# A change to a kernel

A Trainium2 kernel in raw Bass. Each change is traced through the code before it is run; then its result is given, and at the end why.

## The inputs

From the reference program:

~~~python
D_MODEL = 1024
BATCH = 1
SEQ = 512
DEPTH = 1
DEC_BATCH = 8
DEC_SEQ = 4
PAST_LEN = 1024
PAGE_SIZE = 128
NSA_HEADS = 8
NSA_KV = 2
HEAD_DIM = 64
NSA_GROUP = NSA_HEADS // NSA_KV
NSA_W = NSA_HEADS * HEAD_DIM
CMP_STRIDE = 16
CMP_LEN = 2 * CMP_STRIDE
CMP_HID = 128
SEL_BLK = 64
SEL_TOPK = 16
WINDOW = 512
Q_BLOCK = 64
ROPE_THETA = 500000.0
ROPE_DIM = HEAD_DIM // 4
HG_HEADS = 4
HG_DK = 128
HG_DV = 128
HG_W = HG_HEADS * HG_DV
HG_CHUNK = 32
MIX_W = NSA_W + HG_W
MEM_LEN = 256
CA_HEADS = 4
CA_HD = D_MODEL // CA_HEADS
FFN_HID = -(-8 * D_MODEL // (3 * 256)) * 256
IN_SIZES = [NSA_W, 3 * NSA_HEADS] + [NSA_KV * HEAD_DIM] * 6 + [HG_W] * 4
N_IN = sum(IN_SIZES)
EPS = 1e-6
FORCE_SCORE = 1e4
NEG = -1e30
kernel_name = "hymba_nsa_hgrn2_decoder_step"
~~~

The reference program's inputs, by name, type and shape:

~~~text
x_prompt: float32 [1, 512, 1024]
x_sample: float32 [8, 4, 1024]
cache_cmp_k: float32 [1, 80, 128, 2, 64]
cache_cmp_v: float32 [1, 80, 128, 2, 64]
cache_sel_k: float32 [1, 80, 128, 2, 64]
cache_sel_v: float32 [1, 80, 128, 2, 64]
cache_win_k: float32 [1, 8, 512, 2, 64]
cache_win_v: float32 [1, 8, 512, 2, 64]
state_hgrn: float32 [1, 8, 4, 128, 128]
cache_mem_k: float32 [1, 8, 256, 4, 256]
cache_mem_v: float32 [1, 8, 256, 4, 256]
page_table: int32 [8, 8]
mem_prompt: float32 [1, 256, 1024]
norm_mix: float32 [1, 1024]
w_in: float32 [1, 1024, 3352]
cmp_pe_k: float32 [1, 32, 64]
cmp_w1_k: float32 [1, 2048, 128]
cmp_w2_k: float32 [1, 128, 64]
cmp_pe_v: float32 [1, 32, 64]
cmp_w1_v: float32 [1, 2048, 128]
cmp_w2_v: float32 [1, 128, 64]
nsa_out_norm: float32 [1, 512]
hg_lb_logits: float32 [2, 512]
hg_out_norm: float32 [1, 512]
w_out: float32 [1, 1024, 1024]
norm_ca: float32 [1, 1024]
norm_mem: float32 [1, 1024]
ca_wq: float32 [1, 1024, 1024]
ca_wk: float32 [1, 1024, 1024]
ca_wv: float32 [1, 1024, 1024]
ca_wo: float32 [1, 1024, 1024]
norm_ffn: float32 [1, 1024]
ffn_w_gate: float32 [1, 1024, 2816]
ffn_w_up: float32 [1, 1024, 2816]
ffn_w_down: float32 [1, 2816, 1024]
final_norm: float32 [1024]
~~~

## The kernel

This version passes the check below. Parts that the changes do not touch are left out, as marked.

~~~python
from contextlib import ExitStack
import numpy as np
import concourse.bass as bass
from concourse import mybir
F32 = mybir.dt.float32
F32R = mybir.dt.float32r
I32 = mybir.dt.int32
ALU = mybir.AluOpType
ACT = mybir.ActivationFunctionType
AX = mybir.AxisListType.X
P = 128
DM = 1024
KT = DM // P
SEQ = 512
DB, DS = 8, 4
NSMP = DB * DS
TOK = SEQ + NSMP
HALF = TOK // 2
QT = SEQ // P
PAST, PAGE = 1024, 128
NPAGE = PAST // PAGE
PROWS = P // NPAGE
NH, NG, HD = 8, 2, 64
NR = NH // NG
GW = NG * HD
NSAW = NH * HD
STR = 16
SELB = 64
WIN = 512
CHID = 128
HH, HK = 4, 128
MEM = 256
CH, CD = 4, 256
FFN = 2816
FT = FFN // P
EPS = 1e-6
NEG = -1e30
SCALE = HD ** -0.5
CSCALE = CD ** -0.5
CSEG = PAST // STR
NCB = CSEG - 1
PSEG = SEQ // STR
NPB = PSEG - 1
C_Q, C_G, C_CK, C_SK, C_WK, C_HQ, C_HF, C_HI, C_HG = 0, 512, 536, 792, 1048, 1304, 1816, 2328, 2840
LEVELS = [0, 1, 2, 4, 8, 16, 32, 64]
WRING, WSLOT = 2, KT * 256
ARENA = 28100
RAWS, XKS = 4, 4
ROWV = 88
V_MIX, V_CA, V_MEM, V_FFN, V_FIN, V_NSA, V_HG, V_LB, V_PEK, V_PEV = 0, 8, 16, 24, 32, 40, 44, 48, 56, 72
def constants():
    f = np.float32
    rows = np.arange(P)
    parts = {}
    parts["ident"] = np.eye(P)
    parts["causal"] = np.where(rows[None, :] <= rows[:, None], 0.0, NEG)
    t = np.arange(QT)[None, :, None] * P + rows[:, None, None]
    ok = (np.arange(NPB) * STR + 2 * STR - 1)[None, None, :] <= t
    parts["cadd"] = np.where(ok, 0.0, NEG).reshape(P, -1)
    parts["cmul"] = ok.astype(f).reshape(P, -1)
    s, u = rows[:, None], rows[None, :]
    def level(s, u, L):
        if L == 0:
            return s == u
        return (s // (2 * L) == u // (2 * L)) & (s % (2 * L) < L) & (u % (2 * L) >= L)
    parts["hmask"] = np.concatenate([level(s, u[:, rows % (2 * L) >= L] if L else u, L) for L in LEVELS], 1)
    reset = np.ones(TOK)
    reset[0:SEQ:P] = 0
    reset[SEQ::DS] = 0
    parts["reset"] = np.tile(reset, (P, 1))
    pos = np.concatenate([np.arange(SEQ), PAST + np.tile(np.arange(DS), 32)]).reshape(QT + 1, P).T
    inv = f(500000.0) ** (-np.arange(8, dtype=f) / f(8))
    ang = pos.astype(f)[:, :, None] * inv
    parts["rope"] = np.concatenate([np.cos(ang), np.sin(ang)], -1).reshape(P, -1)
    b4, t4 = rows // 32, rows % 4
    kb, kt = np.arange(NSMP) // DS, np.arange(NSMP) % DS
    for r in range(2):
        new = (kb[None, :] == 4 * r + b4[:, None]) & (kt[None, :] <= t4[:, None])
        parts[f"snew{r}"] = np.where(new, 0.0, NEG)
    parts["swin"] = np.where(np.arange(4)[None, :] > t4[:, None], 0.0, NEG)
    grp = b4 * 8 + (rows % 32 // 16) * 4 + t4
    parts["gsum"] = grp[:, None] == grp[None, :]
    parts["jidx"] = np.tile(np.arange(16), (P, 1))
    parts["isg"] = np.stack([rows % 32 // 16 == 0, rows % 32 // 16 == 1], 1)
    parts["page_row"] = rows[:, None] % PROWS
    parts["bsel"] = (rows[:, None] // DS == np.arange(DB)[None, :])
    at, cols = {}, []
    n = 0
    for k, v in parts.items():
        at[k] = (n, v.shape[1])
        n += v.shape[1]
        cols.append(v.astype(f))
    return at, np.ascontiguousarray(np.concatenate(cols, 1), dtype=f)
CLOADS = [("k", 0, 0), ("k", 2, 1), ("k", 4, 2), ("k", 6, 3), ("k", 1, 4), ("k", 3, 5), ("k", 5, 0), ("k", 7, 1),
          ("v", 0, 2), ("v", 2, 3), ("v", 4, 4), ("v", 6, 5), ("v", 1, 0), ("v", 3, 1), ("v", 5, 2), ("v", 7, 3)]
SMS_AT, IMP_AT = 22, 27
CGROUPS = [(0, 2), (0, 0), (0, 1), (1, 2), (1, 0), (1, 1)]
def group_tiles(kv, g4):
    return [8] if g4 == 2 else [4 * g4 + j for j in range(4)]
def plan():
    ring, last, chunks = [], {}, []
    splits, free, signalled = [], [], [0]
    def item(*n):
        ring.append(n)
    def chunk(*n):
        chunks.append(n)
    def used(*n):
        last[n] = len(ring) - 1
    def half(*n, key=None):
        if key is None:
            signalled[0] += 1
        splits.append(n)
        free.append(("item", key) if key else ("signal", signalled[0]))
    def by_feature(c, n):
        chunk(c, n)
        for m in range(2):
            item(c, 2 * n + m)
            half(c, n, m, key=(c, 2 * n + m))
    for k in range(KT):
        item("xT", k)
    item("vec")
    for k in range(KT):
        item("xn", k)
    for c in ("cmp", "sel", "win", "gate", "q0", "q1"):
        chunk(c)
        item(c, "p")
        if c != "gate":
            item(c, "s")
            half(c, 0)
            half(c, 1, key=(c, "s"))
        else:
            half(c, 0, key=(c, "p"))
        if c == "q0":
            item("gateT")
    for s in range(2):
        item("kT", s)
    for rot in range(2):
        for r in range(NR):
            item("qT", rot, r)
    for kv in range(2):
        chunk("w1", kv)
    def tiles(x):
        for n in group_tiles(*CGROUPS[x]):
            item("xk", CGROUPS[x][0], n)
    for x in range(3):
        tiles(x)
    item("kvc", 0, 2)
    tiles(3)
    tiles(4)
    item("kvc", 0, 0)
    used("w1", 0)
    item("pcs")
    item("kvc", 0, 1)
    tiles(5)
    item("kvc", 1, 2)
    item("kvc", 1, 0)
    used("w1", 1)
    units = [(i, r, s) for i in range(QT) for r in range(NR) for s in range(2)]
# ... lines 159 to 170 stand in the diff
    def sample_keys(rd):
        item("wkT", rd, 0)
        item("wkT", rd, 1)
        item("Sw", rd)
        item("sPT", rd, 0)
        item("sPT", rd, 1)
    for b in range(4):
        item("skT", 0, b)
    sample_keys(0)
    for b in range(4):
        item("skT", 1, b)
    sample_keys(1)
    for c in ("hf", "hq"):
        for n in range(2):
            by_feature(c, n)
            if (c, n) == ("hf", 0):
                item("nsum")
            if (c, n) == ("hq", 0):
                item("nT")
    item("A", 0, 0)
    item("A", 0, 1)
    for n, c in enumerate(("hi0", "hi1")):
        chunk(c)
        item(c, "p")
        item(c, "s")
        half(c, 0)
        half(c, 1, key=(c, "s"))
        item("A", n + 1)
    for m in range(HH):
        if m % 2 == 0:
            chunk("hg", m // 2)
        item("hg", m)
        half("hg", m // 2, m % 2, key=("hg", m))
        item("A", m + 3)
    item("A", 7)
    for h in range(HH):
        item("klT", h)
    item("dS", 0)
    item("dS", 1)
    item("o", 0)
    for h in range(HH):
        if h + 1 < HH:
            item("o", h + 1)
        item("osum", h)
    for n in range(2):
        item("mT", n)
    for n in range(4):
        by_feature("wout", n)
    for c in ("wk", "wv"):
        for n in range(4):
            chunk(c, n)
            item(c, n)
            half(c, n, 0)
            half(c, n, 1, key=(c, n))
            if c == "wk" and n == 0:
                item("sum", 1)
    for n in range(2):
        item("mkT", n)
    def keys(*steps):
        for x in steps:
            for u in range(2):
                item("cx", x, u)
    for n in range(4):
        by_feature("wq", n)
        if n in (1, 2):
            keys(n - 1)
    item("cS", 0)
    item("cS", 1)
    keys(2, 3)
    item("cPT", 0)
    item("cO", 0)
    item("cS", 2)
    item("cPT", 1)
    item("cO", 1)
    keys(4)
    item("cS", 3)
    keys(5, 6, 7)
    item("cPT", 2)
    item("cO", 2)
    item("csPT")
    item("cPT", 3)
    item("cO", 3)
    item("csO")
# ... lines 254 to 270 left out
    for rd in range(2):
# ... lines 272 to 275 left out
    return ({n: i for i, n in enumerate(ring)}, {n: i for i, n in enumerate(hold)}, last,
            {n: i for i, n in enumerate(chunks)}, {n: i for i, n in enumerate(splits)}, free,
            {n: i for i, n in enumerate(raws)}, units)
# ... lines 279 to 283 left out
def build(nc, a, out, cat):
    ring, hold, chunk_last, chunks, splits, split_free, raws, units = plan()
    ctx = ExitStack()
    with ctx:
# ... lines 288 to 424 left out
        imp, eqj, mn = small[:, 80:96], small[:, 112:128], small[:, 128:130]
# ... lines 426 to 461 left out
        def raw_free(e, name):
# ... lines 463 to 467 left out
            elif kind == "sk":
                full(e, ("skT", 0, b))
            elif rd == 0:
# ... lines 471 to 509 left out
        def full(e, key):
            e.wait_ge(psum_full, ring[key] + 1)
# ... lines 512 to 519 left out
        def _(pe):
# ... lines 521 to 700 left out
                evac(pe, ("qT", 1, NR - 1))
                evac(pe, ("qT", 1, NR - 2))
                evac(pe, ("qT", 1, NR - 3))
                evac(pe, ("kvc", 0, 2))
                ps = open_item(("pcs",))
                for r in range(NR):
                    for i in range(QT):
                        for g in range(NG):
                            at = g * 512 + (r * QT + i) * NPB
                            last = mm(ps[:, at:at + NPB], qT[g * HD:(g + 1) * HD, r, i * P:(i + 1) * P],
                                      kcT[g * HD:(g + 1) * HD, 8, 0:NPB], start=True, stop=True)
                last.then_inc(psum_full, 1)
            pe.wait_ge(sem("w2_in"), 32)
            for _ in cmp_tiles(0):
                pass
            cmp_hidden(0, cmp_tiles(1), 2)
            cmp_hidden(1, cmp_tiles(2), 2)
            cmp_out(0, 2)
            cmp_hidden(2, cmp_tiles(3, 4), 3)
            cmp_out(0, 0)
            cmp_hidden(3)
            compressed_scores()
            cmp_out(0, 1)
            cmp_hidden(4, cmp_tiles(5), 2)
            cmp_out(1, 2)
            cmp_hidden(5)
            cmp_out(1, 0)
            def score(n):
                i, r, s = units[n]
                ps = open_item(("S", n))
                for g in range(NG):
                    rows = slice(g * HD, (g + 1) * HD)
                    last = mm(ps[:, g * 512:g * 512 + (i + 1) * P], qrT[rows, r, i * P:(i + 1) * P],
                              kT[rows, s, 0:(i + 1) * P], start=True, stop=True)
                last.then_inc(psum_full, 1)
            def probs_t(n):
                i = units[n][0]
                ps = open_item(("PT", n))
                pe.wait_ge(sem("probs_scaled"), n + 1)
                for g in range(NG):
                    for k in range(i + 1):
                        at = (g * (i + 1) + k) * P
                        last = tr(ps[:, at:at + P], Pb[:, n % 2, g * 512 + k * P:g * 512 + (k + 1) * P], ident)
                last.then_inc(psum_full, 1)
            def weigh(n):
                i, r, s = units[n]
                if r == 0 and s == 0:
                    pe.wait_ge(hold_free, hold[("o", i)] - (1 if i else 0))
                    evac(pe, ("PTc", i))
                evac(pe, ("PT", n))
                at = i % 2 * 512 + r * P
                if s == 0:
                    for g in range(NG):
                        hh = g * NR + r
                        mm(HOLD[g * HD:(g + 1) * HD, at:at + P], vc[0:NPB, 8, g * HD:(g + 1) * HD],
                           PTc[0:NPB, i % 2, hh * P:(hh + 1) * P], start=True, stop=False)
                for k in range(i + 1):
                    for g in range(NG):
                        pt = (g * (i + 1) + k) * P
                        last = mm(HOLD[g * HD:(g + 1) * HD, at:at + P], vtok[:, k, s, g * HD:(g + 1) * HD],
                                  PTb[:, n % 2, pt:pt + P], start=False, stop=(s == 1 and k == i))
                if r == NR - 1 and s:
                    last.then_inc(hold_full, 1)
            def sample_compressed(rd):
                if rd == 0:
                    pe.wait_ge(sem("q_diag"), 2)
                    evac(pe, ("kvc", 0, 0))
                    evac(pe, ("kvc", 0, 1))
                qd = [qbd[:, k, rd * P:(rd + 1) * P] for k in range(2)]
                ps = open_item(("sms", rd))
                for b in range(4):
                    mm(ps[32 * b:32 * b + 32, 0:NCB], qd[0][:, 32 * b:32 * b + 32], kcT[:, 4 * rd + b, :],
                       start=True, stop=True)
                for s in range(2):
                    last = mm(ps[:, 64 + 32 * s:96 + 32 * s], qd[1], kT[:, s, SEQ:TOK], start=True, stop=True)
                last.then_inc(psum_full, 1)
            def sample_importance(rd):
                ps = open_item(("imp", rd))
                pe.wait_ge(sem("smp_cmp"), rd + 1)
                mm(ps[:, 0:64], cst("gsum"), cPn[rd], start=True, stop=True).then_inc(psum_full, 1)
# ... lines 781 to 786 stand in the diff
                    ps = open_item(("PTc", i))
                    pe.wait_ge(sem("cmp_probs"), 1)
                    for hh in range(NH):
                        last = tr(ps[0:NPB, hh * P:(hh + 1) * P],
# ... lines 791 to 798 stand in the diff
                if n:
                    weigh(n - 1)
            weigh(len(units) - 1)
            def selected_keys_t(rd, b):
                s, c = raw_count(("sk", rd, b))
                pe.wait_ge(s, c)
                ps = open_item(("skT", rd, b))
                for j in range(8):
                    last = tr(ps[:, j * P:(j + 1) * P], KV[b][:, j * P:(j + 1) * P], ident)
                last.then_inc(psum_full, 1)
            def window_keys_t(rd, p):
                ps = open_item(("wkT", rd, p))
                for x in range(2):
                    b = 2 * p + x
                    pe.wait_ge(wkv_in[b], 16 * (rd + 1))
                    for j in range(4):
                        last = tr(ps[:, (4 * x + j) * P:(4 * x + j + 1) * P], WKV[b][:, j * P:(j + 1) * P], ident)
                last.then_inc(psum_full, 1)
            def selected_scores(rd):
                open_hold(("Ss", rd))
                for b in range(4):
                    evac(pe, ("skT", rd, b))
                for c in range(2):
                    for b in range(4):
                        rows = slice(32 * b, 32 * b + 32)
                        last = mm(HOLD[rows, c * 512:(c + 1) * 512], qbd[:, 1, rd * P + 32 * b:rd * P + 32 * b + 32],
                                  XK[b][:, c * 512:(c + 1) * 512], start=True, stop=True)
                last.then_inc(hold_full, 1)
            def window_scores(rd):
                ps = open_item(("Sw", rd))
                for p in range(2):
                    evac(pe, ("wkT", rd, p))
                for b in range(4):
                    last = mm(ps[32 * b:32 * b + 32, 0:512], qbd[:, 1, rd * P + 32 * b:rd * P + 32 * b + 32],
                              XK[b // 2][:, b % 2 * 512:b % 2 * 512 + 512], start=True, stop=True)
                last.then_inc(psum_full, 1)
            def sample_probs_t(rd):
                ps = open_item(("sPT", rd, 0))
                pe.wait_ge(sem("smp_sel"), rd + 1)
                for j in range(8):
                    last = tr(ps[:, j * P:(j + 1) * P], sS[:, j * P:(j + 1) * P], ident)
                last.then_inc(psum_full, 1)
                ps = open_item(("sPT", rd, 1))
                pe.wait_ge(sem("smp_win"), rd + 1)
                tr(ps[0:32, 0:P], sS[:, 1024:1056], ident)
                tr(ps[0:32, P:2 * P], wS[:, 512:544], ident)
                tr(ps[0:NCB, 2 * P:3 * P], cPn[rd][:, 0:NCB], ident)
                for j in range(4):
                    last = tr(ps[:, (3 + j) * P:(4 + j) * P], wS[:, j * P:(j + 1) * P], ident)
                last.then_inc(psum_full, 1)
            def sample_out(b, br):
                return HOLD[32 * b:32 * b + 32, br * P:(br + 1) * P]
            def fresh_values(br):
                for b in range(4):
                    mm(sample_out(b, br), mPT[0:32, (br - 1) * P + 32 * b:(br - 1) * P + 32 * b + 32],
                       vtok[0:32, QT, br - 1, :], start=True, stop=False)
            def selected_values(rd):
                evac(pe, ("sPT", rd, 0))
                evac(pe, ("sPT", rd, 1))
                open_hold(("PV", rd))
                fresh_values(1)
                for b in range(4):
                    s, c = raw_count(("sv", rd, b))
                    pe.wait_ge(s, c)
                for j in range(8):
                    for b in range(4):
                        last = mm(sample_out(b, 1), sPT[:, j * P + 32 * b:j * P + 32 * b + 32],
                                  KV[RAWS + b][:, j * P:(j + 1) * P], start=False, stop=(j == 7))
                last.then_inc(sem("values_used"), 1)
            def window_values(rd):
                for b in range(4):
                    mm(sample_out(b, 0), mPT[0:NCB, 2 * P + 32 * b:2 * P + 32 * b + 32], vc[0:NCB, 4 * rd + b, :],
                       start=True, stop=True)
                fresh_values(2)
                for b in range(4):
                    pe.wait_ge(wkv_in[RAWS + b], 16 * (rd + 1))
                for j in range(4):
                    for b in range(4):
                        last = mm(sample_out(b, 2), mPT[:, 384 + j * P + 32 * b:384 + j * P + 32 * b + 32],
                                  WKV[RAWS + b][:, j * P:(j + 1) * P], start=False, stop=(j == 3))
                last.then_inc(hold_full, 1)
            for b in range(4):
                selected_keys_t(0, b)
# ... lines 882 to 1211 left out
        def _(act):
# ... lines 1213 to 1303 left out
                    fn(gates[0:NSMP, QT, :], slot(key)[0:NSMP, QT * 24:(QT + 1) * 24], EXP,
                       scale=-1.0).then_inc(freed(key), 1)
            for s in range(2):
                copy_out(("kT", s), kT[:, s, :], slot(("kT", s))[:, 0:TOK])
            for rot in range(2):
                for r in range(NR):
                    copy_out(("qT", rot, r), (qrT if rot else qT)[:, r, :], slot(("qT", rot, r))[:, 0:TOK])
            def gelu_exp(x):
                act.wait_ge(sem("gelu_in"), x + 1)
                w = 504 if CGROUPS[x][1] < 2 else 2 * NPB
                step(fn(HT[:, 0:w], HT[:, 0:w], EXP, scale=-2 * 0.7978845608028654))
                sigmoid(HT[:, 0:w], sem("gelu_sigmoid"))
            def cmp_result(kv, g4):
                key = ("kvc", kv, g4)
                cnt, nb = (4, NCB) if g4 < 2 else (1, NPB)
                if kv == 0:
                    copy_out(key, kcT[:, 4 * g4:4 * g4 + cnt, 0:nb],
                             slot(key)[:, 0:cnt * nb].rearrange("p (b n) -> p b n", b=cnt))
                else:
                    copy_out(key, vc[0:nb, 4 * g4:4 * g4 + cnt, :],
                             slot(key)[0:nb, 0:cnt * GW].rearrange("p (b n) -> p b n", b=cnt))
            def cmp_rows(x, j):
                kv, g4 = CGROUPS[x]
                rows = P if g4 < 2 else SEQ // 8
                key = ("xk", kv, group_tiles(kv, g4)[j])
                full(act, key)
                if g4 < 2:
                    dst = block_rows(x).rearrange("p (m b g s) -> p m b g s", m=4, b=4, g=NG)[:, :, j]
                else:
                    dst = block_rows(x).rearrange("p (m g s) -> p m g s", m=4, g=3)
                from_ = slot(key)[:, 0:8 * rows].rearrange("p (m a s) -> p m a s", m=4, a=2)
                for g in range(NG):
                    for e in range(2):
                        ins = fn(dst[e * HD:(e + 1) * HD, :, g, :], from_[g * HD:(g + 1) * HD, :, e, :], COPY)
                        if g and e:
                            ins.then_inc(freed(key), 1)
                        else:
                            step(ins)
            cmp_rows(0, 0)
            for j in range(4):
                cmp_rows(1, j)
            act.wait_ge(sem("t_stored"), 1)
            for j in range(4):
                cmp_rows(2, j)
                if j == 0:
                    gelu_exp(0)
            cmp_result(0, 2)
            cmp_rows(3, 0)
            for j in range(4):
                if j == 1:
                    gelu_exp(1)
                cmp_rows(4, j)
            cmp_result(0, 0)
            gelu_exp(2)
            act.wait_ge(sem("pcs_in"), 1)
            fn(cP, cP, EXP, scale=SCALE).then_inc(sem("pcs_exp"), 1)
            cmp_result(0, 1)
            for j in range(4):
                cmp_rows(5, j)
                if j == 0:
                    gelu_exp(3)
            cmp_result(1, 2)
            gelu_exp(4)
            cmp_result(1, 0)
            gelu_exp(5)
            cmp_result(1, 1)
            split_to(splits[("hf", 0, 1)])
            def exps(n):
                i, r, s = units[n]
                act.wait_ge(sem("row_max"), n + 1)
                ps, L = slot(("S", n)), (i + 1) * P
                for g in range(NG):
                    at, x = (g * NR + r) * 3 + 1 + s, 2 * (n % 2) + g
                    ins = fn(Pb[:, n % 2, g * 512:g * 512 + L], ps[:, g * 512:g * 512 + L], EXP,
                             bias=snm[:, x:x + 1], scale=SCALE, accum_out=DEN[:, i, at:at + 1])
                    if g:
                        ins.then_inc(freed(("S", n)), 1)
                    else:
                        step(ins)
            exps(0)
# ... lines 1384 to 1396 stand in the diff
                           accum_out=sden[rd][:, 0:1]).then_inc(sem("smp_cmp_exp"), 1)
            def sample_exps(rd):
                act.wait_ge(sem("smp_sel_in"), rd + 1)
                fn(sS, sS, EXP, bias=snm1[rd][:, 1:2], scale=SCALE,
                   accum_out=sden[rd][:, 1:2]).then_inc(sem("smp_sel"), 1)
                act.wait_ge(sem("smp_win_in"), rd + 1)
                fn(wS, wS, EXP, bias=snm1[rd][:, 2:3], scale=SCALE,
                   accum_out=sden[rd][:, 2:3]).then_inc(sem("smp_win"), 1)
            def sample_probs(rd):
                copy_out(("sPT", rd, 0), sPT, slot(("sPT", rd, 0))[:, :])
                key = ("sPT", rd, 1)
                full(act, key)
                step(fn(mPT[0:32, 0:2 * P], slot(key)[0:32, 0:2 * P], COPY))
                step(fn(mPT[0:NCB, 2 * P:3 * P], slot(key)[0:NCB, 2 * P:3 * P], COPY))
                fn(mPT[:, 384:896], slot(key)[:, 384:896], COPY).then_inc(freed(key), 1)
            def keys_in(kind, rd, x):
                if kind == "skT" and rd:
                    act.wait_ge(psum_full, ring[("Sw", 0)] + 1)
                elif kind == "wkT":
                    act.wait_ge(hold_full, hold[("Ss", rd)] + 1)
                copy_out((kind, rd, x), XK[x], slot((kind, rd, x))[:, :])
            keys_in("skT", 0, 0)
            keys_in("skT", 0, 1)
            keys_in("wkT", 0, 0)
            keys_in("wkT", 0, 1)
            sample_exps(0)
            sample_probs(0)
            keys_in("skT", 1, 0)
            keys_in("skT", 1, 1)
            keys_in("wkT", 1, 0)
            keys_in("wkT", 1, 1)
            sample_exps(1)
            sample_probs(1)
            act.wait_ge(hold_free, hold[("o", QT - 1)] + 1)
            fn(SQN.rearrange("p (r t) -> p r t", r=NR), ONT[:, :, 0:SEQ], ACT.Square).then_inc(sem("nsa_squares"), 1)
            split_to(splits[("hf", 1, 0)])
            act.wait_ge(sem("smp_o"), 2)
            def forget(h):
                key = ("hf", h)
                full(act, key)
                fn(two(hK[:, h, :]), halves(slot(key)), EXP, scale=-1.0).then_inc(freed(key), 1)
                split_to(splits[("hf", 0, 0)] + h + 2)
                evac(act, key)
                sigmoid(hK[:, h, :], sem("forget_sigmoid"))
            forget(0)
            act.wait_ge(sem("lb_in"), 1)
            fn(lb, lb, EXP).then_inc(sem("lb_exp"), 1)
            rsqrt(RSTD[:, 0:SEQ], MEAN[:, 0:SEQ])
            forget(1)
            forget(2)
            forget(3)
            act.wait_ge(sem("smp_o_in"), 16)
            fn(Pb[0:NSMP, 0, 0:NSAW], osmp, ACT.Square, accum_out=ss[0:NSMP, QT:QT + 1]).then_inc(sem("smp_squares"), 1)
            rsqrt(rs5[0:NSMP, QT:QT + 1], sm5[0:NSMP, QT:QT + 1])
            act.sem_inc(sem("act_phase"), 1)
            for h in range(HH):
                copy_out(("hq", h), two(hQ[:, h, :]), halves(slot(("hq", h))))
                split_to(splits[("hq", 0, 0)] + h + 2)
            for n in range(2):
                kp, ks_ = (f"hi{n}", "p"), (f"hi{n}", "s")
                cs = slice(n * 256, (n + 1) * 256)
                x = splits[(f"hi{n}", 0)]
                split_to(x + 2)
                copy_out(kp, hi[:, 0:QT, cs], p4(slot(kp)))
                split_to(x + 3)
                copy_out(ks_, hi[0:NSMP, QT, cs], slot(ks_)[0:NSMP, 0:256])
            act.wait_ge(sem("forget_used"), 1)
            for h in range(HH):
                key = ("hg", h)
                full(act, key)
                step(fn(two(hG[:, h, :]), halves(slot(key)), EXP, scale=-1.0))
                fn(two(hF[:, h, :]), halves(slot(key)), COPY).then_inc(freed(key), 1)
                split_to(splits[("hg", 0, 0)] + h + 2)
                evac(act, key)
                sigmoid(hG[:, h, :], sem("gate_sigmoid"))
            def mixed_hi(k):
                fn(OPH[:, k, :], MX[:, k, :] if k >= 4 else ONT[:, k, :], COPY).then_inc(sem("mixed_hi"), 1)
            act.wait_ge(sem("nsa_ready"), 1)
            for f in range(4):
                mixed_hi(f)
            act.wait_ge(sem("mixed"), 4)
# ... lines 1478 to 1630 left out
        def _(dve):
# ... lines 1632 to 1773 left out
            gelu(0)
            pe_column(1)
            gelu(1)
            gelu(2)
            key = ("pcs",)
            dve.wait_ge(sem("t_stored"), 1)
            full(dve, key)
            c4 = cP.rearrange("p (g r n) -> p g r n", g=NG, r=NR)
            ps4 = slot(key)[:, :].rearrange("p (g n) -> p g n", g=2)[:, :, 0:496].rearrange("p g (r n) -> p g r n", r=NR)
            for g in range(NG):
                ins = tt_(c4[:, g], ps4[:, g], bc(cst("cadd"), 1, NR), ALU.add)
                if g:
                    ins.then_inc(freed(key), 1)
                    evac(dve, key)
                else:
                    step(ins)
            c3 = cP.rearrange("p (h n) -> p h n", n=NPB)
            step(v.tensor_reduce(pmx, c3, AX, ALU.max))
            tt_(c3, c3, bc(pmx, 2, NPB), ALU.subtract).then_inc(sem("pcs_in"), 1)
            dve.wait_ge(sem("pcs_exp"), 1)
            step(tt_(cP.rearrange("p (h n) -> p h n", h=NH), cP.rearrange("p (h n) -> p h n", h=NH),
                     bc(cst("cmul"), 1, NH), ALU.mult))
            den = DEN.rearrange("p i (h b) -> p h i b", b=3)[:, :, :, 0]
            step(v.tensor_reduce(den, cP.rearrange("p (h i n) -> p h i n", h=NH, i=QT), AX, ALU.add))
            step(ts(den, den, 1e-20, None, ALU.max))
            share = pmx.rearrange("p (h i) -> p h i", h=NH)
            step(v.reciprocal(share, den))
            step(tt_(share, share, gates[:, 0:QT, :].rearrange("p i (h b) -> p h i b", b=3)[:, :, :, 0], ALU.mult))
            tt_(c3, c3, bc(pmx, 2, NPB), ALU.mult).then_inc(sem("cmp_probs"), 1)
            dve.wait_ge(sem("cmp_probs"), 1)
            for n in range(3, 6):
                gelu(n)
            def row_max(n):
                i = units[n][0]
                key = ("S", n)
                full(dve, key)
                s2 = slot(key)[:, :].rearrange("p (s n) -> p s n", s=2)
                diag = s2[:, :, i * P:(i + 1) * P]
                step(tt_(diag, diag, bc(cst("causal"), 1, 2), ALU.add))
                mx = smx[:, 2 * (n % 2):2 * (n % 2) + 2]
                step(v.tensor_reduce(mx, s2[:, :, 0:(i + 1) * P], AX, ALU.max))
                if n >= 2:
                    evac(dve, ("S", n - 2))
                ts(snm[:, 2 * (n % 2):2 * (n % 2) + 2], mx, -SCALE, None, ALU.mult).then_inc(sem("row_max"), 1)
            def probs_scaled(n):
                i, r, s = units[n]
                evac(dve, ("S", n))
                x = rc[:, 2 * (n % 2):2 * (n % 2) + 2]
                step(v.reciprocal(x, DEN[:, i, :].rearrange("p (g n) -> p g n", g=NG)[:, :, 3 * r + 1 + s]))
                for g in range(NG):
                    p, at = Pb[:, n % 2, g * 512:g * 512 + (i + 1) * P], (g * NR + r) * 3 + 1 + s
                    ins = ts(p, p, x[:, g:g + 1], gates[:, i, at:at + 1], ALU.mult, ALU.mult)
                ins.then_inc(sem("probs_scaled"), 1)
            def rows_out(i):
                dve.wait_ge(hold_full, hold[("o", i)] + 1)
                cp(ONT[:, :, i * P:(i + 1) * P],
                   HOLD[:, i % 2 * 512:(i % 2 + 1) * 512].rearrange("p (r t) -> p r t", r=NR)).then_inc(hold_free, 1)
            def sample_max(rd):
                key = ("sms", rd)
                full(dve, key)
                ps = slot(key)
                step(cp(cS[rd][:, 0:NCB], ps[:, 0:NCB]))
                step(v.memset(cPn[rd], 0.0))
                tt_(fresh[rd].rearrange("p (s n) -> p s n", s=2), ps[:, 64:128].rearrange("p (s n) -> p s n", s=2),
                    bc(cst(f"snew{rd}"), 1, 2), ALU.add).then_inc(freed(key), 1)
                evac(dve, key)
                step(v.tensor_reduce(smx1[rd][:, 0:1], cS[rd][:, 0:NCB], AX, ALU.max))
                ts(snm1[rd][:, 0:1], smx1[rd][:, 0:1], -SCALE, None, ALU.mult).then_inc(sem("smp_cmp_in"), 1)
            def sample_scaled(rd):
                dve.wait_ge(sem("smp_cmp_exp"), rd + 1)
                step(v.reciprocal(coef[rd][:, 0:1], sden[rd][:, 0:1]))
                ts(cPn[rd], cPn[rd], coef[rd][:, 0:1], None, ALU.mult).then_inc(sem("smp_cmp"), 1)
            def sample_dropped(rd):
                key = ("imp", rd)
                full(dve, key)
                v.tensor_reduce(imp, slot(key)[:, 0:64].rearrange("p (j c) -> p j c", c=4), AX,
                                ALU.add).then_inc(freed(key), 1)
                evac(dve, key)
                step(v.tensor_reduce(mn[:, 0:1], imp[:, 1:15], AX, ALU.min))
                step(stt(eqj[:, 0:14], imp[:, 1:15], mn[:, 0:1], cst("jidx")[:, 1:15], ALU.is_le, ALU.mult))
# ... lines 1854 to 1874 stand in the diff
                key = (kind, rd, x)
                full(dve, key)
                if rd:
                    dve.wait_ge(psum_full, ring[("Sw", 0)] + 1)
                cp(XK[x], slot(key)[:, :]).then_inc(freed(key), 1)
            def sample_scores(rd):
                step(cp(sS[:, 1024:1056], fresh[rd][:, 0:32]))
                step(cp(wS[:, 512:544], fresh[rd][:, 32:64]))
                dve.wait_ge(hold_full, hold[("Ss", rd)] + 1)
                for q in range(2):
                    ins = tt_(sS[:, q * 512:(q + 1) * 512].rearrange("p (j k e) -> p j k e", j=4, k=16),
                              HOLD[:, q * 512:(q + 1) * 512].rearrange("p (j k e) -> p j k e", j=4, k=16),
                              bc(drop[rd], 2, 8).unsqueeze(1).broadcast_to([P, 4, 16, 8]), ALU.add)
                    if q:
                        ins.then_inc(hold_free, 1)
                        dve.wait_ge(hold_free, hold[("Ss", rd)] + 1)
                    else:
                        step(ins)
                step(v.tensor_reduce(smx1[rd][:, 1:2], sS, AX, ALU.max))
                ts(snm1[rd][:, 1:2], smx1[rd][:, 1:2], -SCALE, None, ALU.mult).then_inc(sem("smp_sel_in"), 1)
                key = ("Sw", rd)
                full(dve, key)
                cp(wS[:, 0:512], slot(key)[:, 0:512]).then_inc(freed(key), 1)
                evac(dve, key)
                w0 = wS[:, 0:512].rearrange("p (j n) -> p j n", j=4)[:, :, 0]
                step(tt_(w0, w0, cst("swin"), ALU.add))
                step(v.tensor_reduce(smx1[rd][:, 2:3], wS, AX, ALU.max))
                ts(snm1[rd][:, 2:3], smx1[rd][:, 2:3], -SCALE, None, ALU.mult).then_inc(sem("smp_win_in"), 1)
            def sample_mixed(rd):
                c = coef[rd]
                dve.wait_ge(sem("smp_sel"), rd + 1)
                dve.wait_ge(sem("smp_win"), rd + 1)
                dve.wait_ge(sem("gsmp_in"), 16 * 8)
                step(v.reciprocal(c[:, 1:3], sden[rd][:, 1:3]))
                step(tt_(c[:, 1:3], c[:, 1:3], gsmp[:, rd, 1:3], ALU.mult))
                step(cp(c[:, 0:1], gsmp[:, rd, 0:1]))
                dve.wait_ge(hold_full, hold[("PV", rd)] + 1)
                acc = oacc[:, 0:384].rearrange("p (b d) -> p b d", b=3)
                tt_(acc, HOLD[:, 0:384].rearrange("p (b d) -> p b d", b=3), bc(c[:, 0:3], 2, P),
                    ALU.mult).then_inc(hold_free, 1)
            def sample_rows(rd):
                acc = oacc[:, 0:384].rearrange("p (b d) -> p b d", b=3)
                dve.wait_ge(hold_free, hold[("PV", rd)] + 1)
                o2, o3 = oacc[:, 384:512], oacc[:, 512:576]
                step(v.tensor_reduce(o2, acc.rearrange("p b d -> p d b"), AX, ALU.add))
                step(ts(o2[:, 0:HD], o2[:, 0:HD], cst("isg")[:, 0:1], None, ALU.mult))
                if rd:
                    dve.wait_ge(sem("smp_o_out0"), 16 * 4)
                stt(o3, o2[:, HD:P], cst("isg")[:, 1:2], o2[:, 0:HD], ALU.mult, ALU.add).then_inc(sem("smp_o"), 1)
            keys_in("skT", 0, 2)
            keys_in("skT", 0, 3)
            sample_scores(0)
            sample_mixed(0)
            keys_in("skT", 1, 2)
            keys_in("skT", 1, 3)
            sample_rows(0)
            sample_scores(1)
            sample_mixed(1)
            sample_rows(1)
            dve.wait_ge(sem("nsa_squares"), 1)
            step(tt_(SQN[:, 0:1024], SQN[:, 0:1024], SQN[:, 1024:2048], ALU.add))
            tt_(SQN[:, 0:SEQ], SQN[:, 0:SEQ], SQN[:, SEQ:2 * SEQ], ALU.add).then_inc(sem("nsa_sum"), 1)
            step(tt_(lb, GV[:, V_LB + 4:V_LB + 8], GV[:, V_LB:V_LB + 4], ALU.subtract))
            dve.sem_inc(sem("lb_in"), 1)
            dve.wait_ge(sem("lb_exp"), 1)
            step(ts(lb, lb, 1.0, None, ALU.add))
            step(v.reciprocal(lb, lb))
            step(ts(lb1, lb, -1.0, 1.0, ALU.mult, ALU.add))
            step(ts(lbn, lb1, -1.0, None, ALU.mult))
            for h in range(HH):
                dve.wait_ge(sem("forget_sigmoid"), h + 1)
                K, F = hK[:, h, :], hF[:, h, :]
                step(ts(F, K, lb1[:, h:h + 1], lb[:, h:h + 1], ALU.mult, ALU.add))
                step(ts(K, K, lbn[:, h:h + 1], lb1[:, h:h + 1], ALU.mult, ALU.add))
                if h == 0:
                    inverse_rms(("nsum",), SEQ, NSAW, SQN[:, 1024:1024 + SEQ])
                    for r in range(NR):
                        step(stt(ONT[:, r, 0:SEQ], ONT[:, r, 0:SEQ], GV[:, V_NSA + r:V_NSA + r + 1], RSTD[:, 0:SEQ],
                                 ALU.mult, ALU.mult))
            dve.sem_inc(sem("keys_ready"), 1)
# ... lines 1955 to 2240 left out
        def _(pool):
# ... lines 2242 to 2311 left out
            full(pool, ("S", 8))
            gather(4)
            full(pool, ("S", 16))
# ... lines 2315 to 2547 left out
~~~

## The check

Each version is built for the chip and then run in the instruction-level simulator with its race detector on. The run must end, and the outputs must be finite and agree with the reference within bounds. A version can fail by a data race, a semaphore race, a deadlock, NaN or inf, wrong values, a read of memory that it has not written, or a refusal by the build. The simulator fills memory that was never written with NaN and refuses most reads of bytes that still belong to an earlier tile.

## Change 1, to the kernel above

~~~diff
--- before.py
+++ after.py
@@ -159,12 +159,13 @@
     item("S", 0)
     item("kvc", 1, 1)
     item("S", 1)
+    item("S", 2)
     for n in range(len(units)):
         if n % 8 == 0:
             item("PTc", n // 8)
         item("PT", n)
-        if n + 2 < len(units):
-            item("S", n + 2)
+        if n + 3 < len(units):
+            item("S", n + 3)
         for rd in range(2):
             if n in (SMS_AT, IMP_AT):
                 item("sms" if n == SMS_AT else "imp", rd)
@@ -781,6 +782,7 @@
             score(0)
             cmp_out(1, 1)
             score(1)
+            score(2)
             for n in range(len(units)):
                 i = units[n][0]
                 if n % 8 == 0:
@@ -791,8 +793,8 @@
                                   cP[:, (hh * QT + i) * NPB:(hh * QT + i + 1) * NPB], ident)
                     last.then_inc(psum_full, 1)
                 probs_t(n)
-                if n + 2 < len(units):
-                    score(n + 2)
+                if n + 3 < len(units):
+                    score(n + 3)
                 if n in (SMS_AT, IMP_AT):
                     for rd in range(2):
                         sample_compressed(rd) if n == SMS_AT else sample_importance(rd)
@@ -1384,13 +1386,14 @@
             exps(1)
             for n in range(len(units)):
                 i = units[n][0]
+                if n + 2 < len(units):
+                    full(act, ("PT", n))
+                    exps(n + 2)
                 if n % 8 == 0:
                     copy_out(("PTc", i), PTc[0:NPB, i % 2, :], slot(("PTc", i))[0:NPB, :])
                 w = 2 * (i + 1) * P
                 copy_out(("PT", n), PTb[:, n % 2, 0:w], slot(("PT", n))[:, 0:w])
-                if n + 2 < len(units):
-                    exps(n + 2)
-                if n == SMS_AT:
+                if n == SMS_AT + 1:
                     for rd in range(2):
                         act.wait_ge(sem("smp_cmp_in"), rd + 1)
                         fn(cPn[rd][:, 0:NCB], cS[rd][:, 0:NCB], EXP, bias=snm1[rd][:, 0:1], scale=SCALE,
@@ -1854,21 +1857,18 @@
                 step(v.tensor_reduce(mn[:, 1:2], eqj[:, 0:14], AX, ALU.max))
                 step(ts(drop[rd], cst("jidx"), mn[:, 1:2], NEG, ALU.is_equal, ALU.mult))
             row_max(0)
-            row_max(1)
-            probs_scaled(0)
             for n in range(len(units)):
                 if n + 1 < len(units):
-                    probs_scaled(n + 1)
-                if n + 2 < len(units):
-                    row_max(n + 2)
-                if n and n % 8 == 0:
+                    row_max(n + 1)
+                probs_scaled(n)
+                if n > 1 and n % 8 == 1:
                     rows_out(n // 8 - 1)
                 for rd in range(2):
-                    if n == SMS_AT:
+                    if n == SMS_AT + 1:
                         sample_max(rd)
-                    elif n == SMS_AT + 2:
+                    elif n == SMS_AT + 3:
                         sample_scaled(rd)
-                    elif n == IMP_AT:
+                    elif n == IMP_AT + 1:
                         sample_dropped(rd)
             rows_out(QT - 1)
             def keys_in(kind, rd, x):
~~~

### Trace

1. Hunks, in order.
   - Plan (159): adds `item("S", 2)` before the loop, and the loop lists `S n+3` instead of `S n+2`. Ring indices and PSUM slots shift.
   - PE (782): adds `score(2)` before the loop.
   - PE (793): `score(n + 3)` replaces `score(n + 2)`. It writes a ring slot and increments `psum_full`.
   - ACT (1384): `exps(n + 2)` moves ahead of the `PTc` and `PT n` copies, behind a new `full(act, ("PT", n))`. The sample exponential moves to n == 23. Touches `Pb`, `DEN`, `PTb`, `PTc`.
   - DVE (1857): the loop becomes `row_max(n + 1)`, then `probs_scaled(n)`. `rows_out` moves to n % 8 == 1, and the sample steps move to n = 23, 25 and 28. Touches `smx`, `snm`, `rc`, `Pb`, `HOLD`.

2. Does PE fill items in ring order? `full` waits for `psum_full >= ring[key] + 1`, so one mismatch would shift every wait. The plan gives S0, kvc(1,1), S1, S2, PTc0, PT0, S3, PT1, S4. PE runs score(0), cmp_out(1,1), score(1), score(2), then PTc0, probs_t(0), score(3), probs_t(1), score(4). At n = 22 both give PT22, S25, sms0, sms1. At n = 29 both skip the score. The orders agree.

3. How many ring slots exist? The slot allocation lines are left out, but the sizes bound the count. PSUM has 8 banks of 512 fp32 per partition. `HOLD` is used over 1024 columns (`i % 2 * 512`, `c * 512`), which is two banks. A ring slot is read as `slot(key)[:, :]` rearranged into 2 x 512 in `row_max`, and `PT` at i = 3 fills `w = 2*4*128 = 1024` columns, two banks again. Six banks remain, so at most three such slots can exist. Item x therefore opens only after item x-3 is evacuated. `open_item` itself is not printed, but its slot cannot be rewritten safely before that evacuation.

4. Does the start hang? Number S0=0, kvc=1, S1=2, S2=3, PTc0=4, PT0=5, S3=6, PT1=7, S4=8.
   - S2 needs S0 freed, by exps(0) after row_max(0).
   - PTc0 needs kvc(1,1) freed, by `cmp_result(1, 1)`.
   - PT0 needs S1 freed, by exps(1). DVE has run row_max(1) at n=0. PT0 also needs probs_scaled(0), next on DVE.
   - S3 needs S2 freed, by exps(2). ACT n=0 waits for PT0, which precedes S3 on PE, and row_max(2) opens DVE n=1.
   - PT1 needs the PTc0 copy, which follows exps(2) on ACT.
   All of these progress.

5. Is `Pb` overwritten early? exps(n+2) writes `Pb[:, n % 2]`, which probs_t(n) transposes. The new `full(act, ("PT", n))` is met only by the last transpose's increment; matmuls complete in program order by the Trainium skill's TensorE page. DVE's scaling of that half came before PE's `probs_scaled` wait. This is ordered.

6. Is `snm` overwritten while ACT reads it? row_max(n+1) writes the pair last read by exps(n-1). `if n >= 2: evac(dve, ("S", n - 2))` waits for exactly that S, and DVE n=1 with row_max(2) waits for S0. `rc` stays on DVE. `PTb[n % 2]` was read by weigh(n-2), which PE issues in its iteration n-1, before probs_t(n), so `full(PT n)` covers it.

7. Middle trip, n = 8, with the extra PTc. Items run S9, PT7, S10, PTc1, PT8, S11.
   - PTc1 needs S9 freed, and exps(9) waited for only PT7.
   - PT8 needs the copy of PT7, at ACT n=7 after exps(9).
   - S11 needs S10 freed: exps(10) waits for PT8, already issued, and row_max(10) at the head of DVE n=9.
   `rows_out(0)` now sits after that row_max, so it does not block it. It needs weigh(7), which PE issues after score(11). The trip completes.

8. Does the sample pair at n = 22 also fit? Call PT21 index a. Then S24 = a+1, PT22 = a+2, S25 = a+3, sms0 = a+4, sms1 = a+5, PT23 = a+6.
   - S25 needs PT21 copied, at ACT n=21. Fine.
   - sms0 needs S24 freed. exps(24) is at ACT n=22 behind `full(PT 22)`, already issued, and row_max(24) heads DVE n=23. Fine.
   - sms1 needs PT22 copied, later in ACT n=22. Fine.
   - PT23 needs a+3, which is S25, freed.
   S25 is freed only by the `freed(("S", n))` increment in exps(25).

9. When can exps(25) run? ACT n = 23 has 25 < 32, so it executes `full(act, ("PT", 23))` first and `exps(n + 2)` second. PT23 is not full until PE opens it in `probs_t(23)`: `ps = open_item(("PT", n))`. That open waits for S25's evacuation. So ACT waits for PT23, PE waits for S25, and only the instruction behind ACT's wait frees S25. The cycle has no other exit: row_max frees nothing, and no other printed line increments `freed(("S", 25))`.

10. Could the numbers be off by one? In a plain trip the order is S(n+1), PT(n-1), S(n+2), PT(n), so PT(n) reuses S(n+1), whose exps waited only for PT(n-1). Two sample items between S25 and PT23 push the reuse to S(n+2). One PTc does not, because step 7 lands on PT(n-1). In the earlier schedule the same pair put PT23 on S24, freed at ACT n=22 without waiting for PT23. The cycle comes from the deeper prefetch.

11. Remaining places. At n = 27 the items run S30, imp0, imp1, PT28, so PT28 reuses S30, and exps(30) waits for PT28: the same cycle again, never reached. DVE at n = 23 can finish `sample_max`, since sms0 and sms1 both fill. At DVE n=24, row_max(25) also runs, but probs_scaled(24) does not open PT23's slot. Pool waits on `full(pool, ("S", 8))` and `("S", 16)`, which are met earlier.

12. Weighing: ordering of data and semaphore counts closed in steps 2, 5 and 6. The hang at unit 23 is schedule-independent given three two-bank slots, the most PSUM can hold beside `HOLD`. No earlier race was found. The forecast is a deadlock between PE opening PT23 and ACT waiting for PT23 before exps(25).

Verdict before the run: it deadlocks (chance of passing: 4 in 100).

### Result

The version deadlocked.

~~~text
DeadlockException: Deadlock detected!
simulate(): machine quiescent with 7 timeline(s) still parked — deadlock:
  Core 0: PE waits for ACT, ACT waits for PE.
  Core 0: PE is stuck at I-1681 (EventSemaphore, just before kernel.py:744): psum_free1 (Sem102) is 38 and must be >= 39. ACT I-9479 (Activation, kernel.py:1379) would add 1, but comes 2 instructions after I-9476, where ACT is stuck; 68 more instructions would add to it.
  Core 0: ACT is stuck at I-9476 (EventSemaphore, just before kernel.py:1379): psum_full (Sem100) is 118 and must be >= 119. PE I-1687 (Matmult, kernel.py:744) would add 1, but comes 6 instructions after I-1681, where PE is stuck; 202 more instructions would add to it.
  Core 0: PL is stuck at I-12532 (RegisterMove, just before kernel.py:2254): psum_full (Sem100) is 118 and must be >= 137. PE I-1687 (Matmult, kernel.py:744) would add 1, but comes 6 instructions after I-1681, where PE is stuck; 202 more instructions would add to it.
  Core 0: DVE is stuck at I-11064 (TensorTensor, kernel.py:1815): psum_full (Sem100) is 118 and must be >= 120. PE I-1687 (Matmult, kernel.py:744) would add 1, but comes 6 instructions after I-1681, where PE is stuck; 202 more instructions would add to it.
  Core 0: SP is stuck at I-12898 (DMACopy, kernel.py:2431): hold_full (Sem104) is 8 and must be >= 10. PE I-1729 (Matmult, kernel.py:761) would add 1, but comes 42 instructions after I-1681, where PE is stuck; 12 more instructions would add to it.
~~~

## Trying a fix

Step 9 found it: PE's `psum_free1` wait (38, needs 39) is PT23's open, and ACT's `psum_full` wait (118, needs 119) precedes `exps(25)`. Listing and issuing both sample pairs before `score(n + 3)` removes this and step 11's PT28 cycle, keeping the prefetch and the `Pb` guard.

~~~diff
--- before.py
+++ after.py
@@ -165,9 +165,9 @@
             item("PTc", n // 8)
         item("PT", n)
-        if n + 3 < len(units):
-            item("S", n + 3)
         for rd in range(2):
             if n in (SMS_AT, IMP_AT):
                 item("sms" if n == SMS_AT else "imp", rd)
+        if n + 3 < len(units):
+            item("S", n + 3)
     def sample_keys(rd):
         item("wkT", rd, 0)
@@ -794,9 +794,9 @@
                     last.then_inc(psum_full, 1)
                 probs_t(n)
-                if n + 3 < len(units):
-                    score(n + 3)
                 if n in (SMS_AT, IMP_AT):
                     for rd in range(2):
                         sample_compressed(rd) if n == SMS_AT else sample_importance(rd)
+                if n + 3 < len(units):
+                    score(n + 3)
                 if n:
                     weigh(n - 1)
~~~

The order becomes PT22, sms0, sms1, S25, PT23, S26, PTc3, PT24. PT23 now reuses sms0, which DVE frees at n = 23 after `row_max(24)`; S26 reuses sms1, and PTc3 reuses S25 after PT23 is full. PT28 likewise reuses imp0, freed at DVE n = 28. S25 reuses PT22, copied at ACT n = 22. The remaining risk is a race in the later, never reached part or a left-out wait tied to the ring order. Chance of passing: 86 in 100.

The patched version passed the check.

The run ended and passed, so the PT23 cycle is gone and the check met no other fault; the patched version was not run on a chip. The patch cures the cycle and keeps `score(n + 3)` and the `Pb` guard. It gives up some freedom on PE: `score(25)` and `score(30)` now stand behind the sample pairs and their waits. The run did not test the plan and PE hunks apart, and they belong together.

## Why change 1 failed

In a ring of three slots, the instruction that frees an item must not wait, directly or through another engine, for the item three places later or any item after it. The rule follows from slot reuse and from PE filling the items in ring order. Before the change PT23 stood on S24's slot, and `exps(24)` waited for no transpose after PT22. A chip would hang too: each engine waits for an increment that stands behind the other's wait (not run).

The trace in hindsight. Step 9 decided it, on the slot arithmetic of steps 3 and 8, and both hold. Step 3 inferred three slots from bank sizes because `open_item` and the allocation are left out; the message bears that count out, since the printed plan gives PT23 the ring index 118 = 3 * 39 + 1 and PE waits for `psum_free1` to reach 39. Step 11 rightly let DVE run on past the sample maxima: the message finds it waiting for S26. Its second cycle, PT28 on S30's slot, was not reached in the first run.

To carry over. When a change reorders the items of a shared slot ring, as a deeper prefetch does, or adds a wait before the instruction that frees a slot, recount which item each one replaces at every trip with extra items. Check that the freeing instruction does not wait for the item that needs its slot, or for a later one.
